# A change to a kernel

A Trainium2 kernel in raw Bass. Each change is traced through the code before it is run; then its result is given, and at the end why.

## The inputs

From the reference program:

~~~python
D_MODEL = 1024
BATCH = 1
SEQ = 1024
DEPTH = 2
CHUNK = 64
CONV_WIDTH = 512
CONV_GROUPS = 8
CONV_K = 3
RWKV_WIDTH = 512
RWKV_HEAD = 64
RWKV_HEADS = RWKV_WIDTH // RWKV_HEAD
D_DECAY_LORA = 64
D_AAA_LORA = 64
D_GATE_LORA = 128
A_COLS = 3 * CONV_WIDTH
RWKV_COLS = 3 * RWKV_WIDTH + D_DECAY_LORA + D_AAA_LORA + D_GATE_LORA
EVEN_IN_COLS = A_COLS + RWKV_COLS
EVEN_MIX_WIDTH = CONV_WIDTH + RWKV_WIDTH
N_HEADS = 16
N_KV_HEADS = 2
GROUP = N_HEADS // N_KV_HEADS
HEAD_DIM = 64
WINDOW = 128
WINDOW_CHUNKS = WINDOW // CHUNK
BAND = WINDOW_CHUNKS * CHUNK
QKV_COLS = (N_HEADS + 2 * N_KV_HEADS) * HEAD_DIM
D_FF = 4 * D_MODEL
EPS = 1e-6
LNX_EPS = 64e-5
NEG_INF = -1e30
N_EVEN = (DEPTH + 1) // 2
N_ODD = DEPTH // 2
kernel_name = "hybrid_conv_rwkv7_swa_sink_encoder"
_drawn_inputs = setup_inputs
def setup_inputs(seed: int = 0) -> dict:
    key = jax.random.key(seed)
    ks = jax.random.split(key, 32)
    nrm = lambda k, shape, scale: jax.random.normal(k, shape, jnp.float32) * scale
    d = D_MODEL
    return {
        "x": nrm(ks[0], (BATCH, SEQ, d), 1.0),
        "norm_mix": 1.0 + nrm(ks[1], (DEPTH, d), 0.02),
        "norm_mlp": 1.0 + nrm(ks[2], (DEPTH, d), 0.02),
        "mlp_up": nrm(ks[3], (DEPTH, d, D_FF), d ** -0.5),
        "mlp_down": nrm(ks[4], (DEPTH, D_FF, d), D_FF ** -0.5),
        "w_in_ab": nrm(ks[5], (N_EVEN, d, EVEN_IN_COLS), d ** -0.5),
        "conv_w": nrm(ks[6], (N_EVEN, CONV_K, CONV_WIDTH), CONV_K ** -0.5),
        "shift_mu": jax.random.uniform(ks[7], (N_EVEN, RWKV_COLS), jnp.float32),
        "w0": jax.random.uniform(ks[8], (N_EVEN, RWKV_WIDTH), jnp.float32, -3.0, 1.0),
        "w_decay2": nrm(ks[9], (N_EVEN, D_DECAY_LORA, RWKV_WIDTH), 0.5 * D_DECAY_LORA ** -0.5),
        "a0": nrm(ks[10], (N_EVEN, RWKV_WIDTH), 0.1),
        "w_aaa2": nrm(ks[11], (N_EVEN, D_AAA_LORA, RWKV_WIDTH), 0.5 * D_AAA_LORA ** -0.5),
        "w_gate2": nrm(ks[12], (N_EVEN, D_GATE_LORA, RWKV_WIDTH), D_GATE_LORA ** -0.5),
        "k_k": 0.85 + nrm(ks[13], (N_EVEN, RWKV_WIDTH), 0.05),
        "k_a": 1.0 + nrm(ks[14], (N_EVEN, RWKV_WIDTH), 0.05),
        "r_k": nrm(ks[15], (N_EVEN, RWKV_HEADS, RWKV_HEAD), 0.1),
        "lnx_w": 1.0 + nrm(ks[16], (N_EVEN, RWKV_WIDTH), 0.02),
        "lnx_b": nrm(ks[17], (N_EVEN, RWKV_WIDTH), 0.02),
        "w_out_ab": nrm(ks[18], (N_EVEN, EVEN_MIX_WIDTH, d), EVEN_MIX_WIDTH ** -0.5),
        "w_qkv": nrm(ks[19], (N_ODD, d, QKV_COLS), d ** -0.5),
        "q_gain": 1.0 + nrm(ks[20], (N_ODD, HEAD_DIM), 0.02),
        "k_gain": 1.0 + nrm(ks[21], (N_ODD, HEAD_DIM), 0.02),
        "sinks": nrm(ks[22], (N_ODD, N_HEADS), 0.5),
        "w_o": nrm(ks[23], (N_ODD, N_HEADS * HEAD_DIM, d), (N_HEADS * HEAD_DIM) ** -0.5),
    }
def setup_inputs(seed=0):
    import zlib
    import numpy as np
    out = dict(_drawn_inputs(seed))
    spreads = {}
    factors = {'w_decay2': 3.162,
     'a0': 3.376,
     'k_k': 8.0,
     'k_a': 3.184,
     'lnx_w': 8.0,
     'lnx_b': 8.0,
     'q_gain': 8.0,
     'k_gain': 8.0,
     'sinks': 4.662}
    for name, (base, spread) in spreads.items():
        noise = np.random.default_rng([zlib.crc32(name.encode()), seed]).standard_normal(out[name].shape)
        drawn = base * np.exp(spread * noise) if base else spread * noise
        out[name] = __import__('jax').numpy.asarray(drawn.astype(out[name].dtype))
    for name, factor in factors.items():
        out[name] = (out[name] * factor).astype(out[name].dtype)
    return out
~~~

## The kernel

This version passes the check below. Parts that the changes do not touch are left out, as marked.

~~~python
from contextlib import ExitStack
import numpy as np
import concourse.bass as bass
from concourse import mybir
from concourse.alu_op_type import AluOpType as ALU
ACT = mybir.ActivationFunctionType
AXX = mybir.AxisListType.X
F32 = mybir.dt.float32
F32R = mybir.dt.float32r
P = 128
D = 1024
S = 1024
KD = D // P
HALF = 512
NT = S // P
RH = 64
# ... lines 17 to 22 left out
NQ, NKV = 16, 2
WIN = 192
GF = 4
NG = 4096 // P // GF
C_ID, C_BLK, C_ONE, C_MU, C_MX, C_M0, C_RST, C_DIST = 0, 128, 256, 384, 640, 1408, 1536, 2048
C_I32 = C_M0 + 32
C_END = C_DIST + 2 * WIN
# ... lines 30 to 32 left out
V_QS = 88
STAGE = {"in": (0, 0), "out": (26, 26), "mlp0": (34, 34), "qkv": (98, 66), "wo": (108, 76),
# ... lines 35 to 39 left out
def shape_constants():
# ... lines 41 to 58 left out
    dist = np.abs(row - key + RH).astype(np.float32)
    seen = (key // RH == row // RH) | (key // RH == row // RH + 1)
    c[:, C_DIST:C_DIST + WIN] = np.where(seen, dist, np.float32(1e34))
    first = seen & (key >= RH)
    c[:, C_DIST + WIN:C_END] = np.where(first, dist, np.float32(1e34))
    return c
def hybrid_trunk(nc, x, norm_mix, norm_mlp, mlp_up, mlp_down, w_in_ab, conv_w, shift_mu, w0,
# ... lines 66 to 70 left out
    def at(name, shape, kb, dt=F32):
        return nc.alloc_sbuf_tensor_at(name, [P] + shape, dt, offset=base + int(kb * 1024))
    X = at("residual", [KD, S], 0)
# ... lines 74 to 96 left out
    CON = at("constants", [C_END], 189)
    LOR = at("lora_w", [3, 4 * P], 197)
    VT = at("vectors", [96], 203)
    SNK = at("sink_cols", [NQ], 203.375)
    NSNK = at("minus_sinks", [NQ], 203.4375)
# ... lines 102 to 129 left out
    Q = at("q_then_o", [KD, S], 120)
    K2 = at("k_zero_padded", [NKV, 2, S + RH], 152)
    VP = at("v_padded", [S + 2 * RH], 169.5)
    QR = at("head_roots", [2 * NT], 188.75)
    SQ = at("squares", [S], 198.5)
    QST = at("q_tile", [2, KD, P], 32)
    VST = at("v_window", [2, 2, P], 43)
    VTOK = at("v_token_major", [9, P], 190.5)
# ... lines 138 to 144 stand in the diff
            return ctx.enter_context(nc.semaphore(name))
        w_load = [sem("w_load0"), sem("w_load1")]
        w_hi, w_lo = sem("w_hi_done"), sem("w_lo_done")
        acc_done = sem("acc_done")
        acc_free = [sem("acc_free0"), sem("acc_free1")]
        h_hi, h_lo = sem("h_hi_done"), sem("h_lo_done")
        ident_in, const_in, late_in = sem("ident_in"), sem("const_in"), sem("late_const_in")
        x_in = [sem(f"x_in{j}") for j in range(NT)]
        lora_zero, dist_in = sem("lora_pads_zero"), sem("distances_in")
        vec_t, vec_ok, eps_set = sem("vectors_transposed"), sem("vectors_ready"), sem("eps_set")
        pads_zero, conv_zero, shift_zero = sem("attn_pads_zero"), sem("conv_zero"), sem("shift_zero")
        x_tr, x_ev, x_gain = sem("x_transposed"), sem("x_evacuated"), sem("x_gained")
        block = ctx.enter_context(nc.Block())
        seq = {"act": sem("act_waited"), "pool": sem("pool_waited"), "dve": sem("dve_waited"), "pe": sem("pe_waited")}
        def waited(engine, name):
            engine.sem_inc(seq[name], 1)
        ident = CON[:, C_ID:C_ID + P]
        blk = CON[:, C_BLK:C_BLK + P]
        ones = CON[:, C_ONE:C_ONE + P]
# ... lines 164 to 174 left out
        wqkv = w_qkv[0].rearrange("(k p) n -> p k n", p=P)
        wo = w_o[0].rearrange("(k p) n -> p k n", p=P)
        wup = [mlp_up[l].rearrange("(k p) n -> p k n", p=P) for l in range(2)]
        wdn = [mlp_down[l].rearrange("(g k p) n -> g p k n", k=GF, p=P) for l in range(2)]
        def load_unit(sp, slot, u, src, k=8):
            sp.wait_ge(w_lo, u + 1)
            sp.dma_start(WR[:, slot].rearrange("p (k n) -> p k n", k=k), src).then_inc(w_load[slot], 16)
        def split_hi(act, slot, n, need):
            act.wait_ge(w_load[slot], 16 * n + 16)
            act.wait_ge(acc_done, need)
            nc.scalar.copy(WH[:, slot], WR[:, slot]).then_inc(w_hi, 1)
        def split_lo(dve, slot, u):
            dve.wait_ge(w_hi, u + 1)
            nc.vector.tensor_tensor(WL[:, slot], WR[:, slot], WH[:, slot].bitcast(F32),
                                    ALU.subtract).then_inc(w_lo, 1)
# ... lines 190 to 194 left out
        w_sum, s_hi, s_lo = sem("weight_sums"), sem("weight_sums_hi"), sem("weight_sums_lo")
# ... lines 196 to 205 left out
        def product(t, slot, a_slot, a_half, u, nk, step, off, xh, xl, ready=None, new_unit=True, between=None):
            if new_unit:
                t.wait_ge(w_lo, u + 3)
            t.wait_ge(acc_free[a_slot], a_half + 1)
            for k in range(nk):
# ... lines 211 to 216 left out
                for ww, xx in ((w_h, xh), (w_h, xl), (w_l, xh)):
                    first, last = k == 0 and ww is w_h and xx is xh, k == nk - 1 and ww is w_l
# ... lines 219 to 222 left out
            m.then_inc(acc_done, 1)
        def dense_pe(t, name, units):
            u0, a0_ = STAGE[name]
# ... lines 226 to 230 left out
        class Track:
            def __init__(self, name, steps, start=0):
                self.sem, self.steps, self.next, self.start = sem(name), steps, 0, start
            def done(self, instruction, step):
                assert self.steps[self.next] == step, (self.steps[self.next], step)
                self.next = (self.next + 1) % len(self.steps)
                instruction.then_inc(self.sem, 1)
            def wait(self, engine, chunk, step):
                engine.wait_ge(self.sem, len(self.steps) * chunk + (self.start + self.steps.index(step) + 1))
# ... lines 240 to 251 left out
        half_done, half_staged = sem("last_up_half_done"), sem("last_up_half_staged")
        out_tr, out_st, out_dma = sem("out_transposed"), sem("out_staged"), [sem("out_dma0"), sem("out_dma1")]
        def out_part(t, j, ks):
            u0, a0_ = STAGE["out"]
            if ks[0] == 0:
                t.wait_ge(w_lo, u0 + j + 3)
                t.wait_ge(acc_free[j], a0_ // 2 + 1)
            for k in ks:
                t.wait_ge(h_lo, 8 * H_FILL["out"] + k + 1)
                w_h, w_l = WH[:, j, k * P:k * P + P], WL[:, j, k * P:k * P + P]
                for ww, xx in ((w_h, Hh), (w_h, Hl), (w_l, Hh)):
                    first, last = k == 0 and ww is w_h and xx is Hh, k == 7 and ww is w_l
# ... lines 264 to 266 left out
            if ks[-1] == 7:
                m.then_inc(acc_done, 1)
        def out_pe_rest(t):
            u0, a0_ = STAGE["out"]
# ... lines 271 to 282 left out
        acc_banks67 = PS[:, 6:8, :].rearrange("p b n -> p (b n)")
        def by_block(ap):
            return ap.rearrange("p (k m c) -> p k m c", k=4, m=2)
        def mlp_pe(t, l):
            u0, a0_ = STAGE[f"mlp{l}"]
# ... lines 288 to 290 left out
            def up_by_halves(g, j):
                slot = j - 2
                t.wait_ge(w_lo, u0 + 8 * g + j + 3)
                t.wait_ge(acc_free[slot], a0_ // 2 + 2 * g + 1 + 1)
                for half in (1, 0):
                    for k in range(8):
                        w_h, w_l = WH[:, slot, k * P:k * P + P], WL[:, slot, k * P:k * P + P]
                        for ww, xx in ((w_h, Hh), (w_h, Hl), (w_l, Hh)):
                            first, last = k == 0 and ww is w_h and xx is Hh, k == 7 and ww is w_l
                            m = nc.tensor.matmul(acc(slot, half), ww, xx[:, k, half * HALF:(half + 1) * HALF],
                                                 start=first, stop=last)
                    m.then_inc(half_done if half else acc_done, 1)
# ... lines 303 to 374 left out
        sq_pool, sq_last, ss_add = sem("squares_pool"), sem("last_square"), sem("squares_added")
        ss_tok, rms_done, rinv_done = sem("sum_squares_tokens"), sem("rms_done"), sem("rms_inverted")
        rinv_tr, ri_done = sem("rms_inverse_transposed"), sem("rms_inverse_ready")
        x_sq = sem("x_squared")
        NORMS = {"in": 0, "mlp0": 1, "qkv": 2, "mlp1": 3}
        def chunk_done(engine, name, k):
            if name in ("qkv", "end"):
                last = f"p4_{k // 2}" if k % 2 else "p3_3" if k == 6 else f"p2_{k // 2}"
                dn_dve.wait(engine, NG - 1 if name == "qkv" else 2 * NG - 1, last)
            else:
                engine.wait_ge(acc_free[k % 2], (STAGE[name][1] - 8 + k) // 2 + 2)
# ... lines 386 to 388 left out
        def norm_pool(pool, name):
            base = SQUARES[name]
            TT = nc.gpsimd.tensor_tensor
            for k in range(KD - 1):
# ... lines 393 to 396 left out
                if k:
                    pool.wait_ge(sq_pool, base + 2 * k)
                    TT(ST2[:, 0:S], ST2[:, 0:S], ST1[:, 0:S], ALU.add).then_inc(sq_pool, 1)
        q_sq, q_add = sem("next_norm_squares"), sem("next_norm_squares_added")
# ... lines 401 to 408 left out
        def next_hi(act, k):
            if k == 0:
                act.wait_ge(acc_done, STAGE["qkv"][1] + 2)
            nc.scalar.activation(Hh[:, k], X[:, k], ACT.Copy, scale=VT[:, Q_ROW + k:Q_ROW + k + 1]).then_inc(h_hi, 1)
# ... lines 413 to 415 left out
        def next_lo(dve, k):
            dve.wait_ge(h_hi, Q_FILL + k + 1)
            if k == KD - 1:
                dve.wait_ge(ss_add, NORMS["qkv"])
            nc.vector.scalar_tensor_tensor(Hl[:, k], X[:, k], VT[:, Q_ROW + k:Q_ROW + k + 1],
                                           Hh[:, k].bitcast(F32), ALU.mult, ALU.subtract).then_inc(h_lo, 1)
        def next_add(eng, k):
# ... lines 423 to 426 left out
            m.then_inc(q_add if k < KD - 1 else ss_add, 1)
# ... lines 428 to 430 left out
        def next_norm_act(act):
# ... lines 432 to 436 left out
            act.wait_ge(ss_tok, NORMS["qkv"])
            rms_root(act, PS[:, 4, 0:NT])
            rms_spread(act, NORMS["qkv"])
        def next_norm_dve(dve):
# ... lines 441 to 448 left out
            dve.wait_ge(ri_done, NORMS["qkv"] + 1)
        def norm_act(act, name, row):
            n, f = NORMS[name], H_FILL[name]
            act.wait_ge(acc_done, STAGE[name][1] + 2)
            for k in range(KD):
                chunk_done(act, name, k)
                nc.scalar.activation(Hh[:, k], X[:, k], ACT.Copy, scale=VT[:, row + k:row + k + 1]).then_inc(h_hi, 1)
                if k == 0:
                    chunk_done(act, name, KD - 1)
                    nc.scalar.activation(ST0[:, 0:S], X[:, KD - 1], ACT.Square).then_inc(sq_last, 1)
# ... lines 459 to 462 left out
        def rms_root(act, sums):
            nc.scalar.activation(RIV[:, 0:NT], sums, ACT.Sqrt, bias=VT[:, 90:91], scale=1.0 / D).then_inc(rms_done, 1)
        def rms_spread(act, n):
            act.wait_ge(rinv_tr, n + 1)
            nc.scalar.copy(RI[:, :], PS[:, 4:6, :].rearrange("p b n -> p (b n)")).then_inc(ri_done, 1)
        def rms_invert(dve, n):
            dve.wait_ge(rms_done, n + 1)
            nc.vector.reciprocal(RIV[:, 0:NT], RIV[:, 0:NT]).then_inc(rinv_done, 1)
        def norm_dve(dve, name, row):
            n, f = NORMS[name], H_FILL[name]
            for k in range(KD):
# ... lines 474 to 476 left out
                if k == 0:
                    dve.wait_ge(sq_last, SQUARES[name] // 13 + 1)
                    dve.wait_ge(sq_pool, SQUARES[name] + 13)
                    nc.vector.tensor_tensor(ST2[:, 0:S], ST2[:, 0:S], ST0[:, 0:S], ALU.add).then_inc(ss_add, 1)
# ... lines 481 to 483 left out
        def norm_between(t, name):
# ... lines 485 to 491 left out
            def spread():
                t.wait_ge(rinv_done, n + 1)
                for tile in range(NT):
                    m = nc.tensor.transpose(bank(4 + tile // 4)[:, tile % 4],
                                            RIV[:, tile:tile + 1].to_broadcast([P, P]), ident)
                m.then_inc(rinv_tr, 1)
            return {5: spread} if name == "in" else {4: sums, 7: spread} if name == "qkv" else {2: sums, 5: spread}
        def bank(n):
            return PS[:, n, :].rearrange("p (a m) -> p a m", m=P)
        def scale_out(dve, dst, slot):
            nc.vector.tensor_tensor(dst, acc2(slot), RI[:, :], ALU.mult).then_inc(acc_free[slot], 1)
# ... lines 503 to 508 left out
        def mlp_act(act, l, g, last=False, norm_next=False):
            u0, a0_ = STAGE[f"mlp{l}"]
# ... lines 511 to 518 left out
            act.wait_ge(dn_pe.sem, 28 * G + 1)
            split_hi(act, 1, n, ag + 2)
            for j in range(2):
                split_hi(act, j, n + 1, ag + 3 + j)
                act.wait_ge(acc_free[j], a0_ // 2 + 2 * g + 2)
# ... lines 524 to 528 left out
            for c in range(2):
# ... lines 530 to 536 left out
                act.wait_ge(acc_free[c], a0_ // 2 + 2 * g + 3)
# ... lines 538 to 568 left out
        def mlp_pool(pool, l, g):
            u0, a0_ = STAGE[f"mlp{l}"]
            n, G = u0 // 2 + 4 * g, 8 * l + g
            TT = nc.gpsimd.tensor_tensor
            for d in range(4):
# ... lines 574 to 576 left out
                if d < 2:
                    pool.wait_ge(acc_done, a0_ + 4 * g + 3)
                else:
                    dn_pe.wait(pool, G, f"p7_{d - 2}")
                TT(raw[:, 0], a21, a22, ALU.add).then_inc(w_sum, 1)
# ... lines 582 to 587 left out
        def mlp_dve(dve, l, g, last=False, norm_next=False):
            u0, a0_ = STAGE[f"mlp{l}"]
# ... lines 590 to 595 left out
            def lo(dst, src, hi_, step):
                op_hi.wait(dve, G, step)
# ... lines 598 to 601 left out
            def add(step, chunk, half, bank_n, before=None):
                dn_pe.wait(dve, G, step)
# ... lines 604 to 621 left out
            for j in range(2):
                dve.wait_ge(acc_done, ag + j + 3)
                relu(R[j], acc2(j), RI[:, :]).then_inc(acc_free[j], 1)
# ... lines 625 to 632 left out
            for c in range(2):
# ... lines 634 to 642 left out
                dve.wait_ge(acc_done, ag + 2 + c + 3)
                relu(b21[c], acc(c, 0), RI[:, T0H]).then_inc(acc_free[c], 1)
# ... lines 645 to 688 left out
        def out_residual_act(act):
            u0, a0_ = STAGE["out"]
            for n in range(1, 8):
                split_hi(act, (n + 1) % 2, (u0 + n + 1) // 2, a0_ + n + 2)
        def out_residual_dve(dve):
            u0, a0_ = STAGE["out"]
# ... lines 695 to 702 left out
        def residual_act(act, name, units):
            u0, a0_ = STAGE[name]
# ... lines 705 to 707 left out
        def residual_dve(dve, name, units):
            u0, a0_ = STAGE[name]
# ... lines 710 to 838 left out
        def at_start(tile, n):
            return isinstance(tile, int) and tile < n
# ... lines 841 to 856 left out
        def first_prep_pe(t):
            MM, TR = nc.tensor.matmul, nc.tensor.transpose
            def unit(u):
                product(t, u % 2, u % 2, u // 2, u, 8, P, 0, Hh, Hl)
# ... lines 861 to 883 left out
            for half in two:
                for k in range(KD):
                    w_h, w_l = WH[:, 1, k * P:k * P + P], WL[:, 1, k * P:k * P + P]
                    for ww, xx in ((w_h, Hh), (w_h, Hl), (w_l, Hh)):
                        first, last = k == 0 and ww is w_h and xx is Hh, k == KD - 1 and ww is w_l
# ... lines 889 to 962 left out
        def body_pe(t, n):
# ... lines 964 to 1058 left out
            if inv:
                if state:
                    st_dve.wait(t, c, "s1_1")
                else:
                    t.wait_ge(acc_free[1], 14)
# ... lines 1064 to 1097 left out
            if prep:
                prep_act.wait(t, e, "spread")
# ... lines 1100 to 1112 left out
            if state:
                out_act.wait(t, c, "spread")
# ... lines 1115 to 1443 left out
        ya_back, ya_last = sem("ya_back"), sem("ya_last_back")
# ... lines 1445 to 1459 left out
        qk_sq, qk_ms, qk_sd, qk_rc, qk_ex, qk_tr, qk_norm = (
            sem("qk_squared"), sem("qk_mean_square"), sem("qk_root"), sem("qk_inverted"), sem("qk_expanded"),
            sem("qk_inverse_transposed"), sem("qk_normed"))
        k2_in, v_tr, v_tok = sem("k2_in"), sem("v_transposed"), sem("v_token_major")
        SQB = (SQ[:, 0:S], ST2[:, 0:S])
        STB = (ST0[:, 0:S], ST1[:, 0:S])
        def qkv_pe(t):
            u0, a0_ = STAGE["qkv"]
            def unit(j, slot, half, between, ready=None):
                product(t, slot, slot, a0_ // 2 + half, u0 + j, 8, P, 0, Hh, Hl, ready=ready, between=between)
            def mean_square(n, slot):
                t.wait_ge(qk_sq, n + 1)
                for tile in range(NT):
                    m = nc.tensor.matmul(PS[:, 4, 2 * tile:2 * tile + 2], SQB[slot][:, tile * P:tile * P + P],
                                         blk[:, 0:P:RH], start=True, stop=True)
                m.then_inc(qk_ms, 1)
            def spread(n, slot):
                t.wait_ge(qk_ex, n + 1)
                t.wait_ge(qk_norm, n + 2)
                for tile in range(NT):
                    m = nc.tensor.transpose(bank(6 + tile // 4)[:, tile % 4],
                                            SQB[slot][:, tile * P:tile * P + P], ident)
# ... lines 1482 to 1508 stand in the diff
                    .then_inc(qk_sd, 1)
                act.wait_ge(qk_rc, n + 1)
                nc.scalar.copy(SQB[slot].rearrange("p (a m) -> p a m", m=RH), QR[:, :].unsqueeze(2).to_broadcast(
# ... lines 1512 to 1534 stand in the diff
                nc.vector.reciprocal(QR[:, :], QR[:, :]).then_inc(qk_rc, 1)
                dve.wait_ge(qk_tr, n + 1)
            def norm(n, slot, dst):
                invert(n)
                nc.vector.scalar_tensor_tensor(dst, STB[slot], VT[:, V_QS:V_QS + 1], acc_banks67, ALU.mult,
                                               ALU.mult).then_inc(qk_norm, 1)
            def q(n):
                return Q[:, bass.ds(n, 1), :].rearrange("p a n -> p (a n)")
            stage(0, 0, 0, STB[0])
            split_lo(dve, 0, u0 + 2)
            invert(0)
            dve.wait_ge(pads_zero, 3)
            for kv in two:
                rows = slice(RH * kv, RH * kv + RH)
# ... lines 1549 to 1572 stand in the diff
        sc_pe = Track("score_pe", [f"sc{g}" for g in range(4)])
        pv_pe = Track("value_pe", [f"t{w}{g}" for g in range(4) for w in "ab"] + ["pv"])
        sc_dve = Track("score_dve", [f"{w}{g}" for g in range(4) for w in ("b", "max", "neg")] + ["sink"])
        pv_dve = Track("value_dve", ["den", "rcp", "p0", "e0", "e1", "e2", "e3"])
        sc_act = Track("score_act", [f"e{g}" for g in range(4)] + ["sink"])
# ... lines 1578 to 1604 stand in the diff
            if g:
                p_pool.wait(t, tile, f"p{g}")
            else:
                pv_dve.wait(t, tile, f"p{g}")
            if g > 0:
# ... lines 1610 to 1619 stand in the diff
            pv_dve.wait(t, tile, "e3")
            v_pool.wait(t, tile, "v")
            if at_start(tile, 1):
                t.wait_ge(ptb_zero, 1)
            else:
                pv_act.wait(t, tile - 1, "o1")
            for kv in range(NKV):
                for n, pt in enumerate((PTA, PTB)):
                    for par in two:
                        o = PS[RH * par:RH * par + RH, 6 + kv].rearrange("p (a m) -> p a m", m=P)
                        m = nc.tensor.matmul(o, VST[:, s, n, RH * kv:RH * kv + RH], pt[:, 8 * kv + par:8 * kv + 8:2],
# ... lines 1631 to 1636 stand in the diff
                if g == 3 and new is not None and not (isinstance(new, int) and new == NT - 1):
                    score_products(t, new + 1, 1 - s, 0)
                if old is not None:
# ... lines 1640 to 1668 stand in the diff
                        pv_dve.done(nc.vector.reciprocal(STA[:, o, 4], STA[:, o, 4]), "rcp")
                        pv_dve.wait(dve, old, "rcp")
# ... lines 1671 to 1679 stand in the diff
            if old is not None:
                rest_copy(dve, old, 3)
        def rest_copy(dve, tile, g):
            pv_pe.wait(dve, tile, f"tb{g}")
            if g == 0 and not at_start(tile, 1):
# ... lines 1685 to 1695 stand in the diff
                        sc_dve.wait(act, new, "sink")
                        sc_act.done(nc.scalar.activation(STA[:, s, 5], STA[:, s, 3], ACT.Exp), "sink")
                if old is not None:
                    pv_pe.wait(act, old, f"ta{g}")
                    pv_act.done(nc.scalar.copy(PTA[:, 4 * g:4 * g + 4], bank(4)), f"e{g}")
            if old is not None:
                pv_pe.wait(act, old, "pv")
                waited(act, "act")
                for kv in range(NKV):
# ... lines 1705 to 1719 stand in the diff
            one_round(engine, 0, None, 0)
            one_round(engine, 1, 0, 1)
            with engine.Fori(0, (NT - 4) // 2) as i:
                for j in two:
                    one_round(engine, 2 * i + (2 + j), 2 * i + (1 + j), j)
            one_round(engine, NT - 2, NT - 3, 0)
            one_round(engine, NT - 1, NT - 2, 1)
            one_round(engine, None, NT - 1, 0)
        def attn_split(eng, act):
            for k in range(KD):
                if act:
                    if k == 0:
                        pv_act.wait(eng, NT - 1, "o1")
                    nc.scalar.copy(Hh[:, k], Q[:, k]).then_inc(h_hi, 1)
                else:
                    h_lo_split(eng, 4, k, Q[:, k])
        OT = at("out_chunk", [2, NT, P], 32)
        GX = [b[:, 0:S].rearrange("p (k n) -> p k n", k=KD) for b in (ST1, ST2)]
        def x_banks(tile):
            return PS[:, 4 + 2 * (tile % 2):6 + 2 * (tile % 2), :].rearrange("p b (k n) -> p (b k) n", n=P)
# ... lines 1740 to 1751 left out
        def _(sp):
            sp.dma_start(CON[:, 0:C_MU], consts[:, 0:C_MU]).then_inc(ident_in, 16)
# ... lines 1754 to 1760 left out
            sp.dma_start(CON[:, C_MU:C_DIST], consts[:, C_MU:C_DIST]).then_inc(late_in, 16)
# ... lines 1762 to 1765 left out
            sp.dma_start(SNK[:, :], sinks.to_broadcast([P, NQ])).then_inc(late_in, 16)
            for j in two:
                load_unit(sp, j, 12 + j, win[:, :, 3072 + P * j:3072 + P * j + P])
            with sp.Fori(0, 6) as i:
                for j in two:
                    load_unit(sp, j, 14 + 2 * i + j, win[:, :, bass.ds(i * 256 + (1536 + P * j), P)])
            u0 = STAGE["out"][0]
            for j in two:
                load_unit(sp, j, u0 + j, wout[:, :, P * j:P * j + P])
            inv_pe.wait(sp, NT - 1, "tok3")
            sp.dma_start(RKV[:, 8:12, S - P:], ya_dram.rearrange("g p n -> p g n")[:, :, S - P:]).then_inc(ya_last, 16)
            with sp.Fori(1, 4) as i:
                for j in two:
                    load_unit(sp, j, u0 + 2 * i + j, wout[:, :, bass.ds((2 * i + j) * P, P)])
# ... lines 1780 to 1791 stand in the diff
            for j in two:
                sp.sem_inc(out_dma[j], 16)
            with sp.Fori(0, KD // 2) as i:
                for j in two:
                    sp.wait_ge(out_st, 2 * i + (j + 3))
                    sp.dma_start(oo[bass.ds(2 * i + j, 1)].rearrange("a p t n -> p (a t) n"), OT[:, j])\
                        .then_inc(out_dma[j], 16)
            for j in two:
                sp.wait_ge(out_dma[j], 16 * (KD // 2 + 1))
        @block.gpsimd
        def _(pool):
            pool.sem_inc(gl_free, 1)
            pool.sem_inc(w_sum, 16)
            nc.gpsimd.memset(VT[:, 90:91], EPS).then_inc(eps_set, 1)
            nc.gpsimd.memset(VT[:, 91:92], LNX_EPS).then_inc(eps_set, 1)
# ... lines 1807 to 1820 left out
            pool.wait_ge(acc_done, 2 + 26)
# ... lines 1822 to 1841 left out
            with pool.Fori(0, NG) as g:
                mlp_pool(pool, 0, g)
            next_norm_pool(pool)
            residual_done(pool, "qkv")
            nc.gpsimd.memset(K2[:, :, :, :], 0.0).then_inc(pads_zero, 1)
            nc.gpsimd.memset(VP[:, 0:RH], 0.0).then_inc(pads_zero, 1)
            nc.gpsimd.memset(VP[:, RH + S:], 0.0).then_inc(pads_zero, 1)
            pool.wait_ge(qk_norm, 3)
# ... lines 1850 to 1860 stand in the diff
                mlp_pool(pool, 1, g)
        def x_high(act, tile):
            act.wait_ge(x_gain, tile + 1)
            nc.scalar.copy(Hh[:, :, tile * P:tile * P + P], GX[tile % 2]).then_inc(h_hi, 1)
        @block.scalar
        def _(act):
# ... lines 1867 to 1871 left out
            for tile in range(NT):
                cols = slice(tile * P, tile * P + P)
# ... lines 1874 to 1877 left out
                if tile in (4, 6):
                    split_hi(act, tile // 2 - 2, 0, 2)
# ... lines 1880 to 1910 left out
        def _(t):
            t.sem_inc(acc_done, 2)
            t.sem_inc(dn_pe.sem, 1)
# ... lines 1914 to 1921 left out
            def first_units(j, half, between):
                for k in range(KD):
# ... lines 1924 to 1926 left out
                    for ww, xx in ((w_h, Hh), (w_h, Hl), (w_l, Hh)):
                        first, last = k == 0 and ww is w_h and xx is Hh, k == KD - 1 and ww is w_l
                        m = nc.tensor.matmul(acc(j, half), ww, xx[:, k, half * HALF:(half + 1) * HALF],
                                             start=first, stop=last)
                if half:
                    m.then_inc(acc_done, 1)
            x_transposes(0)
            t.wait_ge(const_in, 16 * N_EARLY)
            nc.tensor.transpose(PS[:, 3, 0:V_ROWS], VROW[0:V_ROWS, :], ident[0:V_ROWS, 0:V_ROWS]).then_inc(vec_t, 1)
# ... lines 1936 to 1946 left out
            with t.Fori(1, 11) as i:
                for j in two:
                    product(t, j, j, i, 2 * i + j, 8, P, 0, Hh, Hl)
            t.wait_ge(late_in, 16 * N_LATE)
            first_prep_pe(t)
            for n in range(NT + 1):
                body_pe(t, n)
# ... lines 1954 to 1961 stand in the diff
        @block.vector
        def _(dve):
            dve.sem_inc(w_lo, 2)
            for j in two:
                dve.sem_inc(acc_free[j], 1)
            dve.sem_inc(x_ev, 2)
# ... lines 1968 to 1970 left out
            dve.sem_inc(qk_norm, 2)
            dve.wait_ge(vec_t, 1)
            nc.vector.tensor_copy(VT[:, 0:V_ROWS], PS[:, 3, 0:V_ROWS]).then_inc(vec_ok, 1)
            dve.wait_ge(vec_ok, 1)
            nc.vector.tensor_scalar(VT[:, V_QS:V_QS + 1], VT[:, V_QG:V_QG + 1], float(RH) ** -0.5, None,
                                    ALU.mult).then_inc(vec_ok, 1)
            dve.wait_ge(vec_ok, 2)
            for tile in range(NT + 1):
# ... lines 1979 to 1984 left out
                if tile:
                    dve.wait_ge(h_hi, tile)
                    cols = slice((tile - 1) * P, tile * P)
                    nc.vector.tensor_tensor(Hl[:, :, cols], GX[(tile - 1) % 2], Hh[:, :, cols].bitcast(F32),
                                            ALU.subtract).then_inc(h_lo, 1)
                if tile in (4, 7):
                    split_lo(dve, tile // 7, tile // 7)
# ... lines 1992 to 1994 left out
            prep_dve.done(nc.vector.tensor_tensor(BON[:, 0], bank(B_PREP), part(0, 8), ALU.mult), "bon")
            last_evict(dve)
            for n in range(NT + 1):
                body_dve(dve, n)
            for k in range(4, KD):
                mixed_dve(dve, k)
            out_residual_dve(dve)
            norm_dve(dve, "mlp0", V_MLP)
            with dve.Fori(0, NG - 1) as g:
# ... lines 2004 to 2012 stand in the diff
            norm_dve(dve, "mlp1", V_MLP + KD)
            with dve.Fori(0, NG - 1) as g:
                mlp_dve(dve, 1, g)
            mlp_dve(dve, 1, NG - 1, last=True)
_INS = ["x", "norm_mix", "norm_mlp", "mlp_up", "mlp_down", "w_in_ab", "conv_w", "shift_mu", "w0", "w_decay2",
        "a0", "w_aaa2", "w_gate2", "k_k", "k_a", "r_k", "lnx_w", "lnx_b", "w_out_ab", "w_qkv", "q_gain",
# ... lines 2019 to 2032 left out
~~~

## The check

Each version is built for the chip and then run in the instruction-level simulator with its race detector on. The run must end, and the outputs must be finite and agree with the reference within bounds. A version can fail by a data race, a semaphore race, a deadlock, NaN or inf, wrong values, a read of memory that it has not written, or a refusal by the build. The simulator fills memory that was never written with NaN and refuses most reads of bytes that still belong to an earlier tile.

## Change 1, to the kernel above

~~~diff
--- before.py
+++ after.py
@@ -138,7 +138,9 @@
     PP = at("probs", [2, NQ, WIN], 50)
     PTA = at("probs_t_a", [NQ, P], 74)
     PTB = at("probs_t_b", [NQ, P], 82)
-    STA = at("softmax_stats", [2, 6, NQ], 90)
+    STA = at("softmax_stats", [2, 6, NQ], 195.25)
+    QF = at("first_q_tile", [KD, P], 112)
+    PF = (at("first_probs0", [4, WIN], 180.5), at("first_probs1", [4, WIN], 183.5), at("first_probs2", [4, WIN], 104))
     with ExitStack() as ctx:
         PS = ctx.enter_context(nc.psum_tensor("ps", [P, 8, HALF], F32))
         def sem(name):
@@ -1482,27 +1484,29 @@
                 m.then_inc(qk_tr, 1)
             def norm_steps(n, slot):
                 return {3: lambda: mean_square(n, slot), 6: lambda: spread(n, slot)}
-            def v_transposes():
-                t.wait_ge(acc_free[1], a0_ // 2 + 2)
-                t.wait_ge(pads_zero, 3)
-                t.wait_ge(qk_norm, 3)
-                for n in range(9):
-                    m = nc.tensor.transpose(bank((6, 7, 5)[n // 4])[:, n % 4], VP[:, P * n:P * n + P], ident)
-                m.then_inc(v_tr, 1)
+            def scores(g):
+                return lambda: score_products(t, 0, 0, g)
             unit(0, 0, 0, norm_between(t, "qkv"), ready=(h_lo, 8 * H_FILL["qkv"]))
             unit(1, 1, 0, norm_steps(0, 0))
-            unit(2, 0, 1, {4: v_transposes})
-            t.wait_ge(v_tok, 3)
-            unit(3, 1, 1, norm_steps(1, 0))
             with t.Fori(0, 3) as i:
-                unit(2 * i + 4, 0, i + 2, norm_steps(2 * i + 2, 1))
-                unit(2 * i + 5, 1, i + 2, norm_steps(2 * i + 3, 0))
-            mean_square(8, 1)
-            spread(8, 1)
+                unit(2 * i + 2, 0, i + 1, norm_steps(2 * i + 1, 1))
+                unit(2 * i + 3, 1, i + 1, norm_steps(2 * i + 2, 0))
+            unit(8, 0, 4, norm_steps(7, 1))
+            def spread_and_scores():
+                spread(8, 0)
+                score_products(t, 0, 0, 2)
+            unit(9, 1, 4, {2: scores(0), 3: lambda: mean_square(8, 0), 4: scores(1), 6: spread_and_scores})
+        def v_transposes(t):
+            t.wait_ge(acc_free[1], STAGE["qkv"][1] // 2 + 6)
+            t.wait_ge(qk_norm, 2 + 9)
+            sc_dve.wait(t, 0, "b3")
+            for n in range(9):
+                m = nc.tensor.transpose(bank((6, 7, 5)[n // 4])[:, n % 4], VP[:, P * n:P * n + P], ident)
+            m.then_inc(v_tr, 1)
         def qkv_act(act):
             u0, a0_ = STAGE["qkv"]
             def inverse_root(n, slot):
-                act.wait_ge(qk_norm, 3 if at_start(n, 2) and n == 1 else n + 1)
+                act.wait_ge(qk_norm, n + 1)
                 nc.scalar.activation(SQB[slot], STB[slot], ACT.Square).then_inc(qk_sq, 1)
                 act.wait_ge(qk_ms, n + 1)
                 nc.scalar.activation(QR[:, :], PS[:, 4, 0:2 * NT], ACT.Sqrt, bias=VT[:, 90:91], scale=1.0 / RH)\
@@ -1512,23 +1516,20 @@
                     [P, 2 * NT, RH])).then_inc(qk_ex, 1)
             def step(j, slot, i, n):
                 split_hi(act, slot, u0 // 2 + i + 1, a0_ + j + 3)
-                if n is not None:
-                    act.wait_ge(acc_free[slot], a0_ // 2 + i + 2)
-                    inverse_root(n, slot)
+                act.wait_ge(acc_free[slot], a0_ // 2 + i + 2)
+                inverse_root(n, slot)
             step(0, 0, 0, 0)
-            step(1, 1, 0, None)
-            step(2, 0, 1, 1)
+            step(1, 1, 0, 1)
             with act.Fori(0, 3) as i:
-                step(2 * i + 3, 1, i + 1, 2 * i + 2)
-                step(2 * i + 4, 0, i + 2, 2 * i + 3)
-            act.wait_ge(acc_free[1], a0_ // 2 + 6)
-            inverse_root(8, 1)
+                step(2 * i + 2, 0, i + 1, 2 * i + 2)
+                step(2 * i + 3, 1, i + 1, 2 * i + 3)
+            act.wait_ge(acc_free[0], a0_ // 2 + 6)
+            inverse_root(8, 0)
         def qkv_dve(dve):
             u0, a0_ = STAGE["qkv"]
             def stage(j, slot, n, dst):
                 dve.wait_ge(acc_done, a0_ + j + 3)
-                if n is not None:
-                    dve.wait_ge(qk_norm, 3 if at_start(n, 2) and n == 1 else n + 1)
+                dve.wait_ge(qk_norm, n + 1)
                 scale_out(dve, dst, slot)
             def invert(n):
                 dve.wait_ge(qk_sd, n + 1)
@@ -1549,24 +1550,38 @@
                 m = nc.vector.scalar_tensor_tensor(K2[rows, kv, kv, RH:RH + S], STB[0][rows], VT[rows, V_KG:V_KG + 1],
                                                    acc_banks67[rows], ALU.mult, ALU.mult)
             m.then_inc(qk_norm, 1)
-            stage(1, 1, None, VP[:, RH:RH + S])
+            stage(1, 1, 1, STB[1])
             split_lo(dve, 1, u0 + 3)
+            norm(1, 1, Q[:, 0])
+            with dve.Fori(0, 3) as i:
+                stage(2 * i + 2, 0, 2 * i + 2, STB[0])
+                split_lo(dve, 0, u0 + 2 * i + 4)
+                norm(2 * i + 2, 0, q(2 * i + 1))
+                stage(2 * i + 3, 1, 2 * i + 3, STB[1])
+                split_lo(dve, 1, u0 + 2 * i + 5)
+                norm(2 * i + 3, 1, q(2 * i + 2))
+            stage(8, 0, 8, STB[0])
+            nc.vector.tensor_scalar(NSNK[:, :], SNK[:, :], -1.0, None, ALU.mult).then_inc(nsnk_ok, 1)
+            dve.wait_ge(nsnk_ok, 1)
+            dve.wait_ge(dist_in, 16)
+            first_scores_dve(dve, 0)
+            dve.wait_ge(qk_sd, 9)
+            nc.vector.reciprocal(QR[:, :], QR[:, :]).then_inc(qk_rc, 1)
+            first_scores_dve(dve, 1)
+            dve.wait_ge(qk_tr, 9)
+            nc.vector.scalar_tensor_tensor(Q[:, 7], STB[0], VT[:, V_QS:V_QS + 1], acc_banks67, ALU.mult,
+                                           ALU.mult).then_inc(qk_norm, 1)
+            first_scores_dve(dve, 2)
+            dve.wait_ge(acc_done, a0_ + 9 + 3)
+            first_scores_dve(dve, 3)
+            dve.wait_ge(pads_zero, 3)
+            scale_out(dve, VP[:, RH:RH + S], 1)
+            first_sink_dve(dve)
+        def v_tokens_dve(dve):
             dve.wait_ge(v_tr, 1)
             for n in (0, 1, 2):
                 rows = 4 if n < 2 else 1
                 nc.vector.tensor_copy(VTOK[:, 4 * n:4 * n + rows], bank((6, 7, 5)[n])[:, 0:rows]).then_inc(v_tok, 1)
-            stage(2, 0, 1, STB[0])
-            split_lo(dve, 0, u0 + 4)
-            norm(1, 0, Q[:, 0])
-            with dve.Fori(0, 3) as i:
-                stage(2 * i + 3, 1, 2 * i + 2, STB[1])
-                split_lo(dve, 1, u0 + 2 * i + 5)
-                norm(2 * i + 2, 1, q(2 * i + 1))
-                stage(2 * i + 4, 0, 2 * i + 3, STB[0])
-                split_lo(dve, 0, u0 + 2 * i + 6)
-                norm(2 * i + 3, 0, q(2 * i + 2))
-            stage(9, 1, 8, STB[1])
-            norm(8, 1, Q[:, 7])
         q_pool = Track("q_tile_copied", ["q"])
         v_pool = Track("v_tile_copied", ["v"])
         p_pool = Track("probs_pool", ["p1", "p2", "p3"])
@@ -1578,27 +1593,60 @@
         pv_act = Track("value_act", [f"e{g}" for g in range(4)] + ["o0", "o1"])
         ptb_zero, nsnk_ok = sem("probs_rest_zero"), sem("minus_sinks_ready")
         slopes = [2.0 ** (-8.0 * (h + 1) / NQ) for h in range(NQ)]
-        def score_banks(g):
+        def score_banks(tile, g):
+            if at_start(tile, 1):
+                return PS[:, 4:6, 0:2 * WIN] if g == 3 else PS[:, 0:2, 0:2 * WIN]
             return PS[:, 2 * (g % 2):2 * (g % 2) + 2, 0:2 * WIN]
+        def probs(tile, s, g):
+            return PF[g][:, :, :] if at_start(tile, 1) and g < 3 else PP[:, s, 4 * g:4 * g + 4]
         def q_tile(pool, tile, s):
             if not at_start(tile, 2):
                 sc_pe.wait(pool, tile - 2, "sc3")
                 waited(pool, "pool")
             q_pool.done(nc.gpsimd.tensor_copy(QST[:, s], Q[:, :, bass.ds(tile * P, P)]), "q")
+        q_first = sem("first_q_blocks")
+        def first_pool(pool):
+            pool.wait_ge(acc_done, STAGE["qkv"][1] + 8 + 3)
+            pool.wait_ge(qk_norm, 2 + 7)
+            nc.gpsimd.tensor_copy(QF[:, 0:6], Q[:, 0:6, 0:P]).then_inc(q_first, 1)
+            pool.wait_ge(qk_norm, 2 + 9)
+            q_pool.done(nc.gpsimd.tensor_copy(QF[:, 6:8], Q[:, 6:8, 0:P]), "q")
+            pool.wait_ge(acc_done, STAGE["qkv"][1] + 9 + 3)
+            q_tile(pool, 1, 1)
+            q_pool.wait(pool, 1, "q")
+            nc.gpsimd.memset(PTB[RH:P], 0.0).then_inc(ptb_zero, 1)
+            pool.wait_ge(ptb_zero, 1)
         def v_tile(pool, tile, s):
             if not at_start(tile, 2):
                 pv_pe.wait(pool, tile - 2, "pv")
                 waited(pool, "pool")
             v_pool.done(nc.gpsimd.tensor_copy(VST[:, s], VTOK[:, bass.ds(tile, 2), :]), "v")
         def score_products(t, tile, s, g):
-            if g == 0:
-                q_pool.wait(t, tile, "q")
-            if g >= 2:
-                sc_dve.wait(t, tile, f"b{g - 2}")
-            elif not at_start(tile, 1):
-                sc_dve.wait(t, tile - 1, f"b{g + 2}")
+            if at_start(tile, 1):
+                if g == 0:
+                    t.wait_ge(k2_in, 32)
+                    t.wait_ge(q_first, 1)
+                    t.wait_ge(acc_free[0], STAGE["qkv"][1] // 2 + 6)
+                elif g < 3:
+                    sc_dve.wait(t, 0, f"b{g - 1}")
+                else:
+                    q_pool.wait(t, 0, "q")
+                    t.wait_ge(qk_sd, 9)
+                q = QF
+            else:
+                if g == 0:
+                    q_pool.wait(t, tile, "q")
+                if g >= 2:
+                    sc_dve.wait(t, tile, f"b{g - 2}")
+                elif at_start(tile, 2):
+                    sc_dve.wait(t, 0, ("b2", "b3")[g])
+                    if g:
+                        t.wait_ge(acc_free[1], STAGE["qkv"][1] // 2 + 6)
+                else:
+                    sc_dve.wait(t, tile - 1, f"b{g + 2}")
+                q = QST[:, s]
             for j in two:
-                m = nc.tensor.matmul(score_banks(g)[:, j].rearrange("p (a m) -> p a m", a=2), QST[:, s, 2 * g + j],
+                m = nc.tensor.matmul(score_banks(tile, g)[:, j].rearrange("p (a m) -> p a m", a=2), q[:, 2 * g + j],
                                      K2[:, g // 2, :, bass.ds(tile * P, WIN)], start=True, stop=True)
             sc_pe.done(m, f"sc{g}")
         def probs_transposes(t, tile, s, g):
@@ -1610,10 +1658,10 @@
                 pv_act.wait(t, tile, f"e{g - 1}")
                 pv_dve.wait(t, tile, f"e{g - 1}")
             for j in range(4):
-                m = nc.tensor.transpose(bank(4)[:, j], PP[:, s, 4 * g + j, 0:P], ident)
+                m = nc.tensor.transpose(bank(4)[:, j], probs(tile, s, g)[:, j, 0:P], ident)
             pv_pe.done(m, f"ta{g}")
             for j in range(4):
-                m = nc.tensor.transpose(bank(5)[0:RH, j], PP[:, s, 4 * g + j, P:WIN], ident)
+                m = nc.tensor.transpose(bank(5)[0:RH, j], probs(tile, s, g)[:, j, P:WIN], ident)
             pv_pe.done(m, f"tb{g}")
         def value_products(t, tile, s):
             pv_act.wait(t, tile, "e3")
@@ -1631,6 +1679,11 @@
                                              start=n == 0, stop=n == 1)
             pv_pe.done(m, "pv")
         def round_pe(t, new, old, s):
+            if at_start(new, 1):
+                score_products(t, 0, 0, 3)
+                score_products(t, 1, 1, 0)
+                v_transposes(t)
+                return
             for g in range(4):
                 if new is not None and g < 3:
                     score_products(t, new, s, g + 1)
@@ -1640,29 +1693,40 @@
                     probs_transposes(t, old, 1 - s, g)
             if old is not None:
                 value_products(t, old, 1 - s)
+        def scores_dve(dve, new, s, g):
+            hs = slice(4 * g, 4 * g + 4)
+            first = C_DIST + WIN if at_start(new, 1) else C_DIST
+            sc_pe.wait(dve, new, f"sc{g}")
+            if not at_start(new, 2):
+                pv_pe.wait(dve, new - 2, f"tb{g}")
+            p = probs(new, s, g)
+            for j in range(4):
+                m = nc.vector.scalar_tensor_tensor(
+                    p[:, j], CON[:, first:first + WIN], -slopes[4 * g + j],
+                    score_banks(new, g)[:, j // 2, WIN * (j % 2):WIN * (j % 2) + WIN], ALU.mult, ALU.add)
+            sc_dve.done(m, f"b{g}")
+            sc_dve.wait(dve, new, f"b{g}")
+            sc_dve.done(nc.vector.tensor_reduce(STA[:, s, 0, hs], p, AXX, ALU.max), f"max{g}")
+            sc_dve.wait(dve, new, f"max{g}")
+            sc_dve.done(nc.vector.scalar_tensor_tensor(STA[:, s, 2, hs], STA[:, s, 0, hs], -1.0, NSNK[:, hs],
+                                                       ALU.mult, ALU.min), f"neg{g}")
+        def first_scores_dve(dve, g):
+            scores_dve(dve, 0, 0, g)
+        def first_sink_dve(dve):
+            sc_dve.wait(dve, 0, "neg3")
+            sc_dve.done(nc.vector.tensor_tensor(STA[:, 0, 3], SNK[:, :], STA[:, 0, 2], ALU.add), "sink")
         def round_dve(dve, new, old, s):
             o = 1 - s
-            first = C_DIST + WIN if at_start(new, 1) else C_DIST
-            dist = CON[:, first:first + WIN]
+            if at_start(new, 1):
+                return
             for g in range(4):
                 hs = slice(4 * g, 4 * g + 4)
                 if new is not None:
-                    sc_pe.wait(dve, new, f"sc{g}")
-                    if not at_start(new, 2):
-                        pv_pe.wait(dve, new - 2, f"tb{g}")
-                    for j in range(4):
-                        h = 4 * g + j
-                        m = nc.vector.scalar_tensor_tensor(
-                            PP[:, s, h], dist, -slopes[h],
-                            score_banks(g)[:, j // 2, WIN * (j % 2):WIN * (j % 2) + WIN], ALU.mult, ALU.add)
-                    sc_dve.done(m, f"b{g}")
-                    sc_dve.wait(dve, new, f"b{g}")
-                    sc_dve.done(nc.vector.tensor_reduce(STA[:, s, 0, hs], PP[:, s, hs], AXX, ALU.max), f"max{g}")
-                    sc_dve.wait(dve, new, f"max{g}")
-                    sc_dve.done(nc.vector.scalar_tensor_tensor(STA[:, s, 2, hs], STA[:, s, 0, hs], -1.0, NSNK[:, hs],
-                                                               ALU.mult, ALU.min), f"neg{g}")
+                    scores_dve(dve, new, s, g)
                 if old is not None:
                     if g == 0:
+                        if at_start(old, 1):
+                            v_tokens_dve(dve)
                         sc_act.wait(dve, old, "sink")
                         pv_dve.done(nc.vector.tensor_tensor(STA[:, o, 4], STA[:, o, 4], STA[:, o, 5], ALU.add), "den")
                         pv_dve.wait(dve, old, "den")
@@ -1671,9 +1735,12 @@
                     else:
                         rest_copy(dve, old, g - 1)
                     if g == 0:
+                        pr = probs(old, o, 0)
                         pv_dve.done(nc.vector.tensor_tensor(
-                            PP[:, o, hs], PP[:, o, hs], STA[:, o, 4, hs].unsqueeze(2).to_broadcast([P, 4, WIN]),
+                            pr, pr, STA[:, o, 4, hs].unsqueeze(2).to_broadcast([P, 4, WIN]),
                             ALU.mult), f"p{g}")
+            if old is not None and new is None:
+                split_lo(dve, 0, STAGE["wo"][0])
             if new is not None:
                 sc_dve.wait(dve, new, "neg3")
                 sc_dve.done(nc.vector.tensor_tensor(STA[:, s, 3], SNK[:, :], STA[:, s, 2], ALU.add), "sink")
@@ -1685,11 +1752,14 @@
                 pv_pe.wait(dve, tile - 1, "pv")
             pv_dve.done(nc.vector.tensor_copy(PTB[0:RH, 4 * g:4 * g + 4], bank(5)[0:RH]), f"e{g}")
         def round_act(act, new, old, s):
+            if new is None:
+                split_hi(act, 0, STAGE["wo"][0] // 2, STAGE["wo"][1] + 1)
             for g in range(4):
                 if new is not None:
                     sc_dve.wait(act, new, f"neg{g}")
                     for h in range(4 * g, 4 * g + 4):
-                        m = nc.scalar.activation(PP[:, s, h], PP[:, s, h], ACT.Exp, bias=STA[:, s, 2, h:h + 1],
+                        p = probs(new, s, g)[:, h % 4]
+                        m = nc.scalar.activation(p, p, ACT.Exp, bias=STA[:, s, 2, h:h + 1],
                                                  accum_out=STA[:, s, 4, h:h + 1])
                     sc_act.done(m, f"e{g}")
                     if g == 3:
@@ -1705,15 +1775,22 @@
                     pv_act.done(nc.scalar.copy(Q[:, 4 * kv:4 * kv + 4, bass.ds(old * P, P)], bank(6 + kv)), f"o{kv}")
         def round_pool(pool, new, old, s):
             o = 1 - s
+            if at_start(new, 1):
+                return
             if new is not None and not (isinstance(new, int) and new == NT - 1):
                 q_tile(pool, new + 1, o)
             if old is not None:
                 pv_dve.wait(pool, old, "rcp")
                 for g in (1, 2, 3):
                     hs = slice(4 * g, 4 * g + 4)
+                    pr = probs(old, o, g)
                     p_pool.done(nc.gpsimd.tensor_tensor(
-                        PP[:, o, hs], PP[:, o, hs], STA[:, o, 4, hs].unsqueeze(2).to_broadcast([P, 4, WIN]),
+                        pr, pr, STA[:, o, 4, hs].unsqueeze(2).to_broadcast([P, 4, WIN]),
                         ALU.mult), f"p{g}")
+            if at_start(old, 1):
+                pool.wait_ge(v_tok, 3)
+                v_tile(pool, 0, 0)
+                v_pool.wait(pool, 0, "v")
             if new is not None:
                 v_tile(pool, new, s)
         def attention(engine, one_round):
@@ -1780,12 +1857,14 @@
             load_mlp(sp, 0)
             u0 = STAGE["qkv"][0]
             for j in two:
-                load_unit(sp, j, u0 + j, wqkv[:, :, S + P * j:S + P * j + P])
+                load_unit(sp, j, u0 + j, wqkv[:, :, S - S * j:S - S * j + P])
             dn_pe.wait(sp, NG - 1, "p4_3")
             sp.dma_start(CON[:, C_DIST:], consts[:, C_DIST:]).then_inc(dist_in, 16)
-            with sp.Fori(0, 4) as i:
+            with sp.Fori(0, 3) as i:
                 for j in two:
-                    load_unit(sp, j, u0 + 2 + 2 * i + j, wqkv[:, :, bass.ds((2 * i + j) * P, P)])
+                    load_unit(sp, j, u0 + 2 + 2 * i + j, wqkv[:, :, bass.ds((2 * i + (1 + j)) * P, P)])
+            load_unit(sp, 0, u0 + 8, wqkv[:, :, 7 * P:8 * P])
+            load_unit(sp, 1, u0 + 9, wqkv[:, :, S + P:S + 2 * P])
             load_stage(sp, "wo", wo, 8)
             load_mlp(sp, 1)
             oo = out[0].rearrange("(t p) (k n) -> k p t n", p=P, n=P)
@@ -1850,11 +1929,7 @@
             for kv in two:
                 here, there = slice(RH * kv, RH * kv + RH), slice(RH * (1 - kv), RH * (1 - kv) + RH)
                 pool.dma_start(K2[there, kv, 1 - kv, RH:RH + S], K2[here, kv, kv, RH:RH + S]).then_inc(k2_in, 16)
-            pool.wait_ge(qk_norm, 2 + 9)
-            q_tile(pool, 0, 0)
-            q_pool.wait(pool, 0, "q")
-            nc.gpsimd.memset(PTB[RH:P], 0.0).then_inc(ptb_zero, 1)
-            pool.wait_ge(ptb_zero, 1)
+            first_pool(pool)
             attention(pool, round_pool)
             norm_pool(pool, "mlp1")
             with pool.Fori(0, NG) as g:
@@ -1954,8 +2029,6 @@
             out_pe_rest(t)
             mlp_pe(t, 0)
             qkv_pe(t)
-            t.wait_ge(k2_in, 32)
-            score_products(t, 0, 0, 0)
             attention(t, round_pe)
             dense_pe(t, "wo", 8)
             mlp_pe(t, 1)
@@ -2004,9 +2077,6 @@
                 mlp_dve(dve, 0, g)
             mlp_dve(dve, 0, NG - 1, norm_next=True)
             qkv_dve(dve)
-            nc.vector.tensor_scalar(NSNK[:, :], SNK[:, :], -1.0, None, ALU.mult).then_inc(nsnk_ok, 1)
-            dve.wait_ge(nsnk_ok, 1)
-            dve.wait_ge(dist_in, 16)
             attention(dve, round_dve)
             attn_split(dve, False)
             residual_dve(dve, "wo", 8)
~~~

### Trace

1. Hunks in order.
- STA moves to 195.25. New QF is at 112 (4 KiB); PF0, PF1, PF2 are at 180.5, 183.5, 104 (3 KiB each).
- `qkv_pe`: K is unit 0, Q units 1..8, V unit 9. Tile 0 score groups 0..2 sit inside unit 9, and `v_transposes` leaves the stage.
- `qkv_act` and `qkv_dve`: slots renumbered; split of unit 10 dropped; tile 0 scores, NSNK and sink added to DVE.
- `score_banks`, `probs`, `first_pool` (semaphore `q_first`), `score_products` with new waits.
- `round_pe/dve/act/pool`: round 0 cut down; V tokens and `v_tile(0)` move to round 1; wo unit 0 split in the last round.
- SP load order; removed `k2_in`, NSNK, `dist_in` and `q_tile(0)` lines.

2. Weight columns. Unit 0 takes `S - S*0` = 1024 (K), unit 1 column 0. The loop i=0 gives units 2,3 columns 1P,2P; i=2 gives units 6,7 columns 5P,6P. Unit 8 takes 7P and unit 9 takes S+P (V). DVE writes norm n to Q[n-1]: `norm(1, 1, Q[:, 0])`, i=2 norms 6,7 to Q[5],Q[6], then norm 8 to Q[:,7]. The mapping agrees.

3. Splits. ACT steps 0..7 split units 2..9, and DVE splits 2,3, then 4..9. Unit 10 (=108, wo 0) was formerly split here. Is it lost? `split_hi(act, 0, 54, 77)` and `split_lo(dve, 0, 108)` stand in the last round. DVE waits `w_hi` 109, and ACT issues that split at the start of its last round. SP's load of unit 108 needs `w_lo` 109, given by unit 106's split. The order of `w_hi` and `w_lo` stays intact.

4. Unit counts. `acc_done` begins at 2, so unit 8 ends it at 66+2+9=77 and unit 9 at 78. `acc_free[0]` is 39 after unit 8, and `acc_free[1]` is 39 after unit 9; `STAGE["qkv"][1] // 2 + 6` = 39 in both uses. Unit 9 needs `acc_free[1]` 38, given by stage 7, and `w_lo` u0+12, given by split 9.

5. Early trips for a cycle. ACT step 1 waits for unit 1. PE in unit 1 needs `qk_sq` 1 and `qk_ex` 1, from ACT step 0 and DVE `invert(0)`. ACT `inverse_root(1)` then feeds `norm_steps(1, 1)` in unit 2. Middle trip i=1: unit 4 carries norm 3, unit 5 norm 4. Last: unit 8 carries norm 7. `spread(n)` waits `qk_norm` n+2, which is norm n-1, the last reader of banks 6,7. `qk_norm` n+1 on ACT and DVE is norm n-2, same slot. These hold for n=0 and n=1 because of the initial 2.

6. Unit 9 by hand. k=2: `scores(0)` waits `k2_in` 32, `q_first` 1, `acc_free[0]` 39. Pool gives `q_first` after `acc_done` 77 and `qk_norm` 9 (norm 6), so Q[0:6] is ready; stage 8 gives 39. DVE waits `sc0` and writes b0. k=3: `mean_square(8,0)` needs ACT's Square 9, which needs only acc_free 39 and norm 6. DVE's reciprocal follows `qk_sd` 9. k=4: `scores(1)` waits b0. k=6: spread waits `qk_ex` 9 and norm 7, then group 2 waits b1. DVE takes b1 before it waits `qk_tr` 9, so there is no cycle. DVE then does norm 8, b2, waits 78, and waits `sc3`.

7. Group 3. PE in round 0 waits `q_pool` 1: Pool copies Q[6:8] after `qk_norm` 11 (norm 8). It writes banks 4,5; `qk_sd` 9 closes ACT's read of bank 4. Bank 5's earlier reader was the RI copy, behind the whole stage. Groups 0..2 use banks 0,1 while unit 9 accumulates in the other slot. On has_written, the Trainium skill's PSUM page makes a `first_mm` clear only its own bank, so the open unit 9 sums survive if slot 1 is banks 2,3. `acc` itself is left out.

8. Tile 1. g=0 uses banks 0,1 and waits b2; g=1 uses banks 2,3 and waits b3 plus `acc_free[1]` 39, the V read; g=2 waits its own b0. Each previous reader is covered. Tile 2, g=0 waits tile 1 b2.

9. V path. `v_transposes` writes banks 6,7,5 and waits V in VP (39), norm 8 (11) and b3. The removed `pads_zero` wait: DVE waits `pads_zero` 3 before the VP write, and PE gets it through `acc_free[1]`. `v_tokens_dve` reads the three banks before p0, and PE's first probs transpose waits p0. Value products wait `v_pool`, which Pool gives after `v_tok` 3. Rounds 0 and 1 on Pool: q_tile(2) waits tile 0 `sc3`, rcp comes from DVE after ACT's sink, then p1..p3, v_tile(0), v_tile(1). No ring.

10. Track orders. DVE does b, max, neg for g=0..3, then sink, in `qkv_dve`; `round_dve` returns at tile 0. sc_pe runs sc0..sc3, then tile 1 sc0. q_pool does tile 0, tile 1, then new+1. The assertions hold.

11. Bytes of STA: 2*6*16*4 = 768, so 195.25..196. VTOK ends at 195 and C_DIST starts at 197, so STA lies over C_RST (195..197), constants of the earlier mixing stage. `dist_in` is loaded at 197..198.5, clear of it.

12. QF at 112 and PF2 at 104. The owners are left out. The wait on unit 8 (`acc_done` 77) and the split of wo unit 0 moved to the last round fit slot 0 of WH/WL. TensorE matmuls complete in program order by the Trainium skill's TensorE page, so sc2 implies unit 8 ended. The last-round writes follow tile 0's `pv` and `sc3`. Whether either lies in WR slot 0, where wo loads early, cannot be read here.

13. PF0 and PF1, 180.5..186.5. Probably ST1 and ST2, whose last users are norm 7 and SQB[1]. DVE has waited `qk_tr` 8 there, and its own `nsnk_ok` wait follows norm 7. RI is still read by the V `scale_out`; its address is left out. K2 ends at 169, VP at 174.

14. H region. Tile 0's group 3 goes to PP at 59, with DVE behind `acc_done` 78. QST[:,1] and PTB are written by Pool behind 78. VST, PTA and PP slot 1 come later. PP slot 0 for tile 2 waits tile 0's tb.

15. Operands: Pool touches only SBUF; each DVE score op has one PSUM input; `probs` returns four-head views, indexed `h % 4` by ACT and `j` by PE. `tensor_reduce` reads the whole [4,192] after its b wait.

16. Weighing: no printed line breaks. The riskiest new accesses are PF0..PF2 and QF over unseen owners. QF is closed by `pool.wait_ge(acc_done, STAGE["qkv"][1] + 8 + 3)`, and PF2 by the sc2 wait. The forecast is a pass, with the remaining doubt on unseen addresses.

Verdict before the run: it passes the check (chance of passing: 80 in 100).

### Result

The version passed the check.

## Why change 1 passed

A near version failed with a data race:

~~~text
PsumBankConflict: PSUM bank conflict (core 0): PE WRITE(ps) and the earlier DVE READ(ps) both use PSUM bank 5, partitions 0-31, and nothing orders them: the earlier instruction is DVE instruction #1194 and engine PE is only synchronized with DVE instructions through #1191.
Prior Instruction I-12954 : DVE TensorCopy out=[dt.float32@v_token_major_127_set+1024:[[1152, 128], [1, 128]]] in=[dt.float32@ps_set+2560:[[4096, 128], [1, 128]]]  update:S[v_token_major]++1
[cut]
~~~

From that version to this one:

~~~diff
--- before.py
+++ after.py
@@ -1726,4 +1726,6 @@
                 if old is not None:
                     if g == 0:
+                        if at_start(old, 1):
+                            v_tokens_dve(dve)
                         sc_act.wait(dve, old, "sink")
                         pv_dve.done(nc.vector.tensor_tensor(STA[:, o, 4], STA[:, o, 4], STA[:, o, 5], ALU.add), "den")
@@ -1738,6 +1740,4 @@
                             pr, pr, STA[:, o, 4, hs].unsqueeze(2).to_broadcast([P, 4, WIN]),
                             ALU.mult), f"p{g}")
-                        if at_start(old, 1):
-                            v_tokens_dve(dve)
             if old is not None and new is None:
                 split_lo(dve, 0, STAGE["wo"][0])
~~~

The tight spot is PSUM bank 5 in round 1. `v_transposes` puts the ninth V block there. `v_tokens_dve` copies it out, and PE then reuses bank 5 for tile 0's group 0 (`bank(5)[0:RH, j]`). For that group PE's wait on the vector queue is `pv_dve.wait(t, tile, f"p{g}")`, that is p0. In the passing version `v_tokens_dve(dve)` stands before den, rcp and p0. Each of these increments only after its instruction, and the three copies precede them, so p0 covers the bank 5 read.

The near version called `v_tokens_dve(dve)` just after p0. Its message fits exactly: PE "is only synchronized with DVE instructions through #1191", and the open read is #1194, three copies later. The output offset 1024 is VTOK block 8 (8 x 128), and PSUM offset 2560 is 5 x 512, bank 5. Partitions 0-31 lie inside the 64 that `bank(5)[0:RH]` writes. The message names bank 5 and a PE write; that the write is the tb0 transpose is likely, read from the code.

The deciding rule is the message's: a PE write and a DVE read of one bank need an order. The Trainium skill's PSUM page says the same per bank and quadrant, and reports a hardware error and wrong reads for overlap. The near version on a chip: not run.

The trace in hindsight. The forecast was right. Step 9 decided it: `v_tokens_dve` "reads the three banks before p0", and PE's first probs transpose waits p0. That is the exact order the near version lacked, though step 16 ranked PF0..PF2 and QF as riskier. Recounted: `acc_done` 77 and 78, `acc_free` 39, `w_lo` 110 for unit 9, `qk_norm` 9 and 11, and STA 195.25 to 196. Step 7's bank numbers for slot 1, step 12's owners of QF and PF2, and step 13's "Probably ST1 and ST2" rested on left-out lines. The pass settles those overlaps for the simulator only.

To carry over. When a PSUM read-out moves to another place in an engine's queue, find the increment the bank's next writer on another engine waits for, and check that the read-out carries it or is issued before the compute instruction carrying it.
